# A change to a kernel

A Trainium2 kernel in Tile. Each change is traced through the code before it is run; then its result is given, and at the end why.

## The inputs

From the reference program:

~~~python
D_MODEL = 1024
BATCH = 1
SEQ = 256
DEPTH = 1
CHUNK = 64
Q_BLOCK = 128
ATT_HEADS = 8
ATT_HEAD_DIM = 64
ATT_WIDTH = ATT_HEADS * ATT_HEAD_DIM
IDX_HEADS = 8
IDX_DIM = 64
TOPK_MAX = 256
REL_BUCKETS = 32
REL_MAX_DIST = 1024
CONV_CH = 512
CONV_WIDTH = 31
N_BRANCH = 2
PEER_HEADS = 8
N_KEYS = 128
N_EXPERTS = N_KEYS * N_KEYS
PEER_QDIM = 256
PEER_HALF = PEER_QDIM // 2
PEER_TOPK = 16
PEER_TOKEN_BLOCK = 128
PLE_DIM = 256
EPS = 1e-6
IN_WIDTHS = (ATT_WIDTH, ATT_WIDTH, ATT_WIDTH, IDX_HEADS * IDX_DIM, IDX_DIM, IDX_HEADS, 2 * CONV_CH, N_BRANCH * D_MODEL)
IN_TOTAL = 3 * ATT_WIDTH + IDX_HEADS * IDX_DIM + IDX_DIM + IDX_HEADS + 2 * CONV_CH + N_BRANCH * D_MODEL
CTX_LEN = 256
GRID_W = 64
D_MIX = D_MODEL
D_CONV = D_MIX // 2
D_RWKV = D_MIX - D_CONV
RWKV_HEAD = 64
RWKV_HEADS = D_RWKV // RWKV_HEAD
W_LORA = 64
A_LORA = 64
G_LORA = 128
N_DIR = 2
D_FF = ((8 * D_MODEL // 3 + 127) // 128) * 128
PROJ = 3 * D_CONV + 3 * D_RWKV + W_LORA + A_LORA + G_LORA
def setup_inputs(seed=0):
    out = dict(first_inputs(seed))
    for name, value in second_inputs(seed + 1).items():
        if name != "x":
            out[name + "_2"] = value
    return out
def setup_inputs(seed=0):
    import zlib
    import numpy as np
    out = dict(_drawn_inputs(seed))
    spreads = {}
    factors = {'rel_bias': 3.026,
     'b_gate': 5.868,
     'q_norm_g': 3.935,
     'k_norm_g': 4.287,
     'conv_ln_b': 3.869,
     'ple_norm_g': 6.212,
     'ctx_2': 8.0,
     'c_ctx_2': 8.0,
     'ada_b_2': 4.541,
     'rw_w0_2': 3.631,
     'rw_w_up_2': 8.0,
     'rw_a0_2': 2.868,
     'rw_k_k_2': 24.172,
     'rw_k_a_2': 8.0,
     'rw_ln_g_2': 5.931,
     'rw_ln_b_2': 64.0,
     'ffn_conv_b_2': 40.77,
     'norm2_g_2': 3.113}
    for name, (base, spread) in spreads.items():
        noise = np.random.default_rng([zlib.crc32(name.encode()), seed]).standard_normal(out[name].shape)
        drawn = base * np.exp(spread * noise) if base else spread * noise
        out[name] = __import__('jax').numpy.asarray(drawn.astype(out[name].dtype))
    for name, factor in factors.items():
        out[name] = (out[name] * factor).astype(out[name].dtype)
    return out
~~~

## The kernel

This version passes the check below. Parts that the changes do not touch are left out, as marked.

~~~python
import math
from contextlib import ExitStack
from itertools import chain, cycle
import numpy as np
import concourse.bass as bass
import concourse.tile as tile
from concourse import mybir
from concourse._compat import with_exitstack
import concourse._compat as _compat
def _warn_once_fixed(msg, *args, **kwargs):
    pass
_compat.warn_once_per_call_stack = _warn_once_fixed
# ... lines 13 to 22 left out
OP = mybir.AluOpType
AX = mybir.AxisListType
PSUM = bass.MemoryType.PSUM
# ... lines 26 to 28 left out
H = 8
# ... lines 30 to 35 left out
CH = 64
HB = CH // 2
NCH = 128 // CH
NEG = -3.0e38
GONE = -3.3e38
_C = {}
_off = 0
for _n, _w in (("ident2", 64), ("chunk", NCH), ("nmb_0", 128), ("nmb_1", 128),
               ("nmx_0", 128), ("nmx_1", 128), ("mst_0", 128), ("mst_1", 128), ("min_0", 128), ("min_1", 128),
               ("ones", 1), ("iota", 50)):
    _C[_n] = (_off, _w)
    _off += _w
NCST = _off
# ... lines 49 to 64 left out
_off = 0
for _n, _w in (("ffn", D), ("final", D), ("gate", 2 * D),
               ("lng", 512)):
    _R[_n] = (_off, _w)
    _off += _w
NROW = _off
@with_exitstack
def block_kernel(ctx: ExitStack, tc: tile.TileContext, I, out):
    nc = tc.nc
    def pool(name, bufs=1, space=None, stack=ctx, side="left"):
        kw = {"reuse_waits": "tile", "side": side} if space is None else {"space": space}
        return stack.enter_context(tc.tile_pool(name=name, bufs=bufs, **kw))
    ps = pool("ps", space=PSUM)
    pers = pool("pers")
    cur = {}
    def use_stage(p, r=4, hi=0, every=0, tags=("wr",)):
        cur["w"] = (p, r, hi, every, tags)
        cur.setdefault("n", 0)
    sm = pool("sm")
    dr = pool("dr", space=DRAM)
    def bank(tag="mm", bufs=4, shape=(128, 512), name=None):
        return ps.tile(list(shape), F32, tag=tag, bufs=bufs, name=name or tag)
    def tp_bank():
        return bank("tp", 2)
    x = pers.tile([128, NT, D], F32, name="x")
    ident = pers.tile([128, 128], F32, name="ident")
    cst = pers.tile([128, NCST], F32, name="cst")
    vec = pers.tile([128, NVEC], F32, name="vec")
    nc.sync.dma_start(out=x[:, 0], in_=I["x"][:128, :])
    nc.sync.dma_start(out=ident, in_=I["ident"])
    nc.sync.dma_start(out=vec, in_=I["vec"])
    def C(n):
        o, w = _C[n]
        return cst[:, o:o + w]
# ... lines 99 to 104 stand in the diff
    sqrt0 = pers.tile([128, 1], F32, name="sqrt0")
    nc.scalar.activation(sqrt0, epsc[:, 0:1], AF.Sqrt)
    def row(p, n, tag=None, o=0, w=None, bufs=1, t=None):
        ro, rw = _R[n]
        w = w or rw
        if t is None:
            t = p.tile([128, w], F32, tag=tag or "row_" + n, name="row_" + n, bufs=bufs)
        src = I["rows"]
        nc.sync.dma_start(out=t, in_=bass.AP(tensor=src.tensor, offset=src.offset + ro + o, ap=[[0, 128], [1, w]]))
        return t
    rows4 = pers.tile([4, 512], F32, name="rows4")
    def spread(n):
        i = ROWS4.index(n)
        p = bank()
        nc.tensor.matmul(p, ident[:4, i:i + 1].to_broadcast([4, 128]), rows4, start=True, stop=True)
        return p
    def split(h, l, src):
        nc.scalar.activation(h, src, AF.Copy)
        nc.vector.tensor_tensor(l, src, h.bitcast(F32), op=OP.subtract)
    def stage(src, n=1024, to=None):
        wst, nr, nh, every, tags = cur["w"]
        cur["n"] += 1
        w = wst.tile([128, 1024], F32, tag=tags[cur["n"] % len(tags)], bufs=nr, name="wr") if to is None else to
        nc.sync.dma_start(out=w[:, :n], in_=src)
        if not nh:
            return w,
        wh, wl = [wst.tile([128, 1024], F32R, tag=i, bufs=nh, name=i) for i in ("wh", "wl")]
        nc.scalar.activation(wh[:, :n], w[:, :n], AF.Copy)
        e = nc.gpsimd if cur["n"] * every % 4 < every else nc.vector
        e.tensor_tensor(wl[:, :n], w[:, :n], wh[:, :n].bitcast(F32), op=OP.subtract)
        return wh, wl
    def parts(a, b):
        return [(a[0], b[0])] if len(a) == 1 else [(a[0], b[0]), (a[0], b[1]), (a[1], b[0])]
    def times(o, x_j, w_j, start, stop):
# ... lines 139 to 141 left out
    def lin2(X, nk, srcs, tiles, done, ncol=512, kper=2, tag="mm"):
        acc = {t: bank(tag, 4 if tag == "mm" else 2) for t in tiles}
        for s, src in enumerate(srcs):
            w = stage(src, kper * ncol)
            for j in range(kper):
                kc = s * kper + j
                w_j = [a[:, j * ncol:(j + 1) * ncol] for a in w]
                for i, t in enumerate(tiles):
                    x_j = [a[:, kc, i * 128:(i + 1) * 128] for a in X]
# ... lines 151 to 153 left out
    def lin1(X, src, T, o):
        w = stage(src)
        for kc in range(8):
            times(o, [a[:, kc * 128:(kc + 1) * 128] for a in w], [a[:, kc, :T] for a in X], kc == 0, kc == 7)
    def whole(p, tag, nk=8, T=256):
        return p.tile([128, nk, T], F32, tag=tag, name=tag),
    def hl(p, tag, nk=8, T=256):
        h = p.tile([128, nk, T], F32R, tag=tag + "h", name=tag + "h")
        l = p.tile([128, nk, T], F32R, tag=tag + "l", name=tag + "l")
        return h, l
    def transpose_into(X, src, c0, n=8, k0=0):
        for g in range(0, n, 4):
            m = min(4, n - g)
            p = tp_bank()
            for j in range(m):
                nc.tensor.transpose(p[:, j * 128:(j + 1) * 128], src[:, (g + j) * 128:(g + j + 1) * 128], ident)
            pv = p[:, :m * 128].rearrange("p (k t) -> p k t", k=m)
            nc.scalar.activation(X[0][:, k0 + g:k0 + g + m, c0:c0 + 128], pv, AF.Copy)
    def heads(a):
        return a.rearrange("p (h d) -> p h d", h=H)
    def v4(p):
        return p.rearrange("p (b t) -> p b t", b=4)
    def to_bank(src, n=4):
        p = tp_bank()
        for j in range(n):
            nc.tensor.transpose(p[:, j * 128:(j + 1) * 128], src(j), ident)
# ... lines 180 to 188 left out
    HALF = [slice(0, 512), slice(512, D)]
# ... lines 190 to 212 left out
    def diag_of(r):
        d = sm.tile([128, 128], F32, tag="diag", name="diag")
        nc.vector.tensor_scalar(d, ident, r, None, op0=OP.mult)
        return d
    def norm_T(src, g, X, c0=0, shift=None, diag=None, p_=None):
        for q in range(0, 8, 4):
            p = tp_bank()
            for j in range(4):
                b = src[:, (q + j) * 128:(q + j + 1) * 128]
                if diag is None:
                    nc.tensor.transpose(p[:, j * 128:(j + 1) * 128], b, ident)
                else:
                    nc.tensor.matmul(p[:, j * 128:(j + 1) * 128], b, diag, start=True, stop=True)
            o = [t[:, q:q + 4, c0:c0 + 128] for t in X]
            w = o[0] if len(o) == 1 else junk(p_).rearrange("p (k t) -> p k t", k=4) if p_ else None
            for k in range(4):
                pk, gk = p[:, k * 128:(k + 1) * 128], g[:, q + k:q + k + 1]
                if w is None:
                    end = nc.scalar.activation(o[0][:, k], pk, AF.Copy, scale=gk).ins
# ... lines 232 to 236 left out
                elif shift is None:
                    end = nc.scalar.activation(w[:, k], pk, AF.Copy, scale=gk).ins
                else:
                    end = nc.scalar.activation(w[:, k], pk, AF.Identity, scale=gk, bias=shift[:, k:k + 1]).ins
            if w is not None and len(o) == 2:
                if q:
                    end = nc.scalar.activation(o[0], w, AF.Copy).ins
# ... lines 244 to 247 left out
    def halves(p, tag="hn", bufs=2):
        return [p.tile([128, 512], F32, tag=tag, name=tag, bufs=bufs) for _ in range(2)]
    mod = dr.tile([48, 128], F32, name="mod")
    scv = pers.tile([128, 8, 2], F32, name="scv")
    mcol = pers.tile([128, 2, 6, 8], F32, name="mcol")
    def ada_out(p_, j, n, products, tag):
        p = bank(tag, 4 if tag == "mm" else 2)
# ... lines 255 to 260 left out
        if part in (2, 5):
            nc.tensor.transpose(p[:4, 128:256], mcol[:, 0, part, k0:k0 + 4], ident)
            mt = p_.tile([4, 128], F32, tag="adat", name="adat")
# ... lines 264 to 269 left out
    def ada(p_, j):
        w = []
        for kp in range(4):
            w.append(p_.tile([128, 2, 512], F32, tag="wada", bufs=WADA, name="wada"))
# ... lines 274 to 278 left out
        ada_out(p_, j, 2, products, "mm")
# ... lines 280 to 290 left out
    sv = pg.tile([128, NT, H, 2, TOPK], F32, name="sv")
    si = pg.tile([128, NT, H, 2, TOPK], F32, name="si")
# ... lines 293 to 301 left out
    def subkeys_one(t, sc):
        for c in range(2):
            p = bank()
# ... lines 305 to 308 left out
            nc.scalar.activation(qp, p[:, :128], AF.Copy)
            p = bank()
            last = nc.tensor.matmul(p[:, :128], qp, sk0[:, c], start=True, stop=True).ins
            end = nc.scalar.activation(sc[:, c * 128:(c + 1) * 128], p[:, :128], AF.Copy).ins
        return last, end
    def subkeys(h):
        qp = pa.tile([128, 2, 256], F32, tag="qp", name="qp", bufs=2)
        for c in range(2):
            p = bank()
            lin1(h2T, I["w_peer_q"][2 * h + c], 256, p[:, :256])
            nc.scalar.activation(qp[:, c], p[:, :256], AF.Copy)
# ... lines 320 to 322 left out
        for t in range(NT):
            p = bank()
# ... lines 325 to 327 left out
            nc.scalar.activation(sc[t], p[:, :256], AF.Copy)
        return sc
    def best(t, h, sc):
        for c in range(2):
            s = sc[:, c * 128:(c + 1) * 128]
            iu = sm.tile([128, TOPK], U32, tag="iu", name="iu", bufs=2)
            for r in range(2):
                v8 = sv[:, t, h, c, r * 8:(r + 1) * 8]
                nc.vector.max(out=v8, in_=s)
                nc.vector.max_index(out=iu[:, r * 8:(r + 1) * 8], in_max=v8, in_values=s)
                if r == 0:
                    nc.vector.match_replace(out=s, in_to_replace=v8, in_values=s, imm_value=GONE)
# ... lines 340 to 349 left out
    def pairs(t, h, eng):
        cs = pg.tile([128, NCAND], F32, tag="cs", name="cs", bufs=2)
        ci = pg.tile([128, NCAND], F32, tag="ci", name="ci", bufs=2)
        for dst, src in ((cs, sv), (ci, si)):
            a, b = src[:, t, h, 0], src[:, t, h, 1]
            for o, i, m, w in strips:
                eng.tensor_tensor(dst[:, o:o + m * w].rearrange("p (m w) -> p m w", m=m),
                                  a[:, i:i + m, None].to_broadcast([128, m, w]),
                                  b[:, None, :w].to_broadcast([128, m, w]), op=OP.add)
        return cs, ci
    def route(t, h, cs, ci, early=0):
# ... lines 361 to 363 left out
        for r in range(2):
            v8 = ts[:, r * 8:(r + 1) * 8]
            nc.vector.max(out=v8, in_=cs)
            nc.vector.max_index(out=tj[:, r * 8:(r + 1) * 8], in_max=v8, in_values=cs)
            if r == 0:
                nc.vector.match_replace(out=cs, in_to_replace=v8, in_values=cs, imm_value=GONE)
# ... lines 370 to 372 left out
        for e0, e1 in ((0, early), (early, TOPK)) if early else ((0, TOPK),):
            n = e1 - e0
            oh = pg.tile([128, TOPK, NCAND], F32, tag="oh", name="oh")[:, :n]
            nc.vector.tensor_tensor(oh, C("iota")[:, None, :].to_broadcast([128, n, NCAND]),
                                    tjf[:, e0:e1, None].to_broadcast([128, n, NCAND]), op=OP.is_equal)
            nc.vector.tensor_tensor(oh, oh, ci[:, None, :].to_broadcast([128, n, NCAND]), op=OP.mult)
            nc.vector.tensor_reduce(ef[:, e0:e1], oh, op=OP.add, axis=AX.X)
            done = nc.vector.tensor_copy(eidx[t, h][:, e0:e1], ef[:, e0:e1]).ins
        return ts, done
    def weigh(t, h, ts, _=None):
# ... lines 383 to 389 left out
    with ExitStack() as st:
# ... lines 391 to 401 left out
        def load_bias(t):
            S = 128 * (t + 1)
            b = p1.tile([128, H, S], F32, tag="bias", name="bias", bufs=1)
            a = brd[:, :]
            nc.sync.dma_start(out=b, in_=bass.AP(tensor=a.tensor, offset=a.offset + 128 - t * 128,
                                                 ap=[[1, 128], [512, H], [1, S]]))
# ... lines 408 to 421 left out
        def head_norm_T(dst, gcol):
            def done(t, p):
# ... lines 424 to 426 left out
                nc.vector.tensor_reduce(ss, sq.rearrange("p (h d) -> p h d", h=H), op=OP.add, axis=AX.X)
                r = rstd_of(sm, ss, 8, 1.0 / 64, epsc[:, 0:1], "rstd8")
                qn = p1.tile([128, 512], F32, tag="qn", name="qn", bufs=2)
                nc.vector.tensor_tensor(qn.rearrange("p (h d) -> p h d", h=H),
                                        p.rearrange("p (h d) -> p h d", h=H),
                                        r[:, :, None].to_broadcast([128, H, 64]), op=OP.mult)
                tr = tp_bank()
                for j in range(4):
                    nc.tensor.transpose(tr[:, j * 128:(j + 1) * 128], qn[:, j * 128:(j + 1) * 128], ident)
                nc.scalar.activation(dst[:, :, t * 128:(t + 1) * 128], tr.rearrange("p (k t) -> p k t", k=4),
                                     AF.Copy, scale=gcol)
            return done
        def qi_done(t, p):
            qn = p1.tile([128, 512], F32, tag="qn", name="qn", bufs=2)
            nc.scalar.activation(qn, p, AF.Copy)
            tr = tp_bank()
            for j in range(4):
                nc.tensor.transpose(tr[:, j * 128:(j + 1) * 128], qn[:, j * 128:(j + 1) * 128], ident)
            nc.vector.tensor_copy(qiT[:, :, t * 128:(t + 1) * 128], tr.rearrange("p (k t) -> p k t", k=4))
        def ki_done(t, p):
            ki = p1.tile([128, 128], F32, tag="ki", name="ki")
            nc.scalar.activation(ki, p[:, :128], AF.Copy)
            nc.vector.tensor_copy(wi[:, t], p[:, 128:136])
            tr = tp_bank()
            nc.tensor.transpose(tr[:, :128], ki, ident)
            nc.scalar.activation(kiT[:, t * 128:(t + 1) * 128], tr[:, :128], AF.Copy)
        W = I["w_att"]
        both = [0, 1]
# ... lines 455 to 457 left out
        def index(t):
            S = 128 * (t + 1)
            score = p1.tile([128, 256], F32, tag="score", name="score", bufs=1)
            for g in range(2):
                for s in range(2):
                    p = bank("ac", 2)
                    for b in range(2):
                        nc.tensor.matmul(p[:, b * S:(b + 1) * S],
                                         qiT[s * 64:(s + 1) * 64, 2 * g + b, t * 128:(t + 1) * 128],
                                         kiT[s * 64:(s + 1) * 64, :S], start=True, stop=True)
                    rl = p1.tile([128, 512], F32, tag="rl", name="rl", bufs=2)
                    nc.scalar.activation(rl[:, :2 * S], p[:, :2 * S], AF.Relu)
                    for b in range(2):
                        h = 2 * (2 * g + b) + s
                        r = rl[:, b * S:(b + 1) * S]
                        if h == 0:
                            nc.vector.tensor_scalar(score[:, :S], r, wi[:, t, 0:1], None, op0=OP.mult)
                        else:
                            nc.vector.scalar_tensor_tensor(score[:, :S], r, wi[:, t, h:h + 1], score[:, :S],
                                                           op0=OP.mult, op1=OP.add)
            nc.vector.scalar_tensor_tensor(score[:, :S], score[:, :S], idx_scale, vis[:, t, :S],
                                           op0=OP.mult, op1=OP.add)
            work = p1.tile([128, 256], F32, tag="work", name="work", bufs=1)
            m8 = sm.tile([128, 8], F32, tag="m8", name="m8", bufs=2)
            cur = score
            for _ in range(8):
                nc.vector.max(out=m8, in_=cur[:, :S])
                nc.vector.match_replace(out=work[:, :S], in_to_replace=m8, in_values=cur[:, :S], imm_value=GONE)
                cur = work
            negm = p1.tile([128, 256], F32, tag="negm", name="negm", bufs=2)
            nc.vector.tensor_tensor(negm[:, :S], work[:, :S], score[:, :S], op=OP.is_equal)
            nc.vector.tensor_scalar(negm[:, :S], negm[:, :S], -1.0e30, None, op0=OP.mult)
            NM[t] = negm
        def attention(t):
            S = 128 * (t + 1)
            load_bias(t)
            negm = NM[t]
            lg = p1.tile([128, H, S], F32, tag="lg", name="lg")
            for g in range(2):
                for s in range(2):
                    p = bank("ac", 2)
                    for b in range(2):
                        h = 2 * (2 * g + b) + s
                        o = p[:, b * S:(b + 1) * S]
                        nc.tensor.matmul(o, flip, bias[t][:, h], start=True, stop=False)
                        nc.tensor.matmul(o, qT[s * 64:(s + 1) * 64, 2 * g + b, t * 128:(t + 1) * 128],
                                         kT[s * 64:(s + 1) * 64, 2 * g + b, :S], start=False, stop=True)
                    nc.vector.tensor_tensor(lg[:, 4 * g + s:4 * g + s + 3:2, :],
                                            p[:, :2 * S].rearrange("p (s k) -> p s k", s=2),
                                            negm[:, None, :S].to_broadcast([128, 2, S]), op=OP.add)
            nmx = sm.tile([128, 8], F32, tag="nmx", name="nmx")
            nc.vector.tensor_reduce(nmx, lg, op=OP.max, axis=AX.X, negate=True)
            se = sm.tile([128, 8], F32, tag="se", name="se")
            for h in range(H):
                nc.scalar.activation(lg[:, h], lg[:, h], AF.Exp, bias=nmx[:, h:h + 1], accum_out=se[:, h:h + 1])
            nc.vector.reciprocal(se, se)
            po = bank("ac", 2)
            for h in range(H):
                tr = tp_bank()
                for j in range(t + 1):
                    nc.tensor.transpose(tr[:, j * 128:(j + 1) * 128], lg[:, h, j * 128:(j + 1) * 128], ident)
                pT = p1.tile([128, 256], F32, tag="pT", name="pT", bufs=2)
                nc.scalar.activation(pT[:, :S], tr[:, :S], AF.Copy)
                for j in range(t + 1):
                    nc.tensor.matmul(po[:, h * 64:(h + 1) * 64], pT[:, j * 128:(j + 1) * 128],
                                     vt[:, j, h * 64:(h + 1) * 64], start=j == 0, stop=j == t)
            ot = p1.tile([128, 512], F32, tag="qn", name="ot", bufs=2)
            nc.vector.tensor_tensor(ot.rearrange("p (h d) -> p h d", h=H), po.rearrange("p (h d) -> p h d", h=H),
                                    se[:, :, None].to_broadcast([128, H, 64]), op=OP.mult)
# ... lines 527 to 532 stand in the diff
        nc.sync.dma_start(out=vis, in_=I["vis"])
        flip = p1.tile([128, 128], F32, name="flip")
        nc.sync.dma_start(out=flip, in_=I["flip"])
        qg8 = p1.tile([128, 1], F32, name="qg8")
        nc.vector.tensor_scalar(qg8, V1("qg"), 0.125, None, op0=OP.mult)
        for t in range(NT):
            index(t)
        ohb = p1.tile([32, 512], F32, tag="sq", name="ohb", bufs=2)
        nc.sync.dma_start(out=ohb, in_=I["oh"])
        rb = p1.tile([32, 8], F32, name="rb")
        nc.sync.dma_start(out=rb, in_=I["rel_bias"])
        pb = bank()
        nc.tensor.matmul(pb[:8, :], rb, ohb, start=True, stop=True)
        brel = p1.tile([8, 512], F32, tag="qn", name="brel", bufs=2)
        nc.vector.tensor_copy(brel, pb[:8, :])
        brd = dr.tile([8, 512], F32, name="brd")
        nc.sync.dma_start(out=brd, in_=brel)
        u = p1.tile([128, 4, TAPS - 1 + 256], F32, tag="u", name="u")
        nc.vector.memset(u[:, :, :TAPS - 1], 0.0)
        for j in range(4):
            p = bank()
            lin1(hT, I["w_glu"][2 * j], 256, p[:, :256])
            lin1(hT, I["w_glu"][2 * j + 1], 256, p[:, 256:])
            sg = pA.tile([128, 256], F32, tag="sg", name="sg", bufs=2)
            nc.scalar.activation(sg, p[:, 256:], AF.Sigmoid)
            nc.vector.tensor_tensor(u[:, j, TAPS - 1:], p[:, :256], sg, op=OP.mult)
        lin2(hT, 8, [W[4 * 0 + s] for s in range(4)], both, head_norm_T(qT, qg8))
        lin2(hT, 8, [W[4 * 1 + s] for s in range(4)], both, head_norm_T(kT, V1("kg")))
        lin2(hT, 8, [W[4 * 2 + s] for s in range(4)], both,
             lambda t, p: nc.scalar.activation(vt[:, t], p, AF.Copy))
        for t in range(NT):
            attention(t)
        sc2 = scv.rearrange("p k s -> p (k s)")
        nc.scalar.activation(sc2, V("c"), AF.Sigmoid)
# ... lines 567 to 583 left out
        pm = bank()
        for j in range(4):
            nc.tensor.matmul(pm[:, :256], mean, yc[:, j], start=j == 0, stop=j == 3)
        nc.vector.tensor_tensor(yc, yc, pm[:, None, :256].to_broadcast([128, 4, 256]), op=OP.subtract)
        sqc = p1.tile([128, 4, 256], F32, tag="u", name="sqc")
        nc.scalar.activation(sqc, yc, AF.Square)
        pm = bank()
# ... lines 591 to 595 left out
        nc.vector.tensor_tensor(yc, yc, rc[:, None, :].to_broadcast([128, 4, 256]), op=OP.mult)
# ... lines 597 to 605 left out
        for n in range(2):
            sl = slice(n * 512, (n + 1) * 512)
# ... lines 608 to 626 left out
        def add_out(t, tag):
            for n in range(2):
                p = bank(tag, 4 if tag == "mm" else 2)
# ... lines 630 to 668 left out
    def experts(t, h, pacc):
        last = h == H - 1 and t == NT - 1
# ... lines 671 to 673 left out
        for g, width in groups:
# ... lines 675 to 690 left out
            for n in range(width):
                nc.scalar.activation(dg_[:, n:n + 1], dots[:, n:n + 1], AF.Copy,
# ... lines 693 to 695 left out
            if h == H - 1 and g == groups[-1 - last][0]:
# ... lines 697 to 699 left out
            for n in range(g, g + width):
# ... lines 701 to 703 left out
                if n in to_pe and not (h == H - 1 and n >= TOPK - 2):
                    dg = pg.tile([128, 128], F32, tag="dg", name="dg", bufs=2)
                    nc.scalar.activation(dg, ident, AF.Copy, scale=c)
                    for q in range(2):
                        nc.tensor.matmul(pacc[q], dg, v[:, q * 512:(q + 1) * 512],
                                         start=first and n == to_pe[0], stop=h == H - 1 and n == TOPK - 4)
                else:
                    for q in HALF if last and n == TOPK - 1 else [slice(0, D)]:
# ... lines 712 to 719 left out
    for t in range(NT):
# ... lines 721 to 723 left out
        pacc = [bank("ac", 2) for _ in range(2)]
        for h in range(H):
# ... lines 726 to 731 left out
            else:
                for g in range(h + 1 if h else 0, min(h + 2, H)):
                    with tc.issue_after(unit_end[H + g - LEAD]):
                        weigh(1, g, *route(1, g, *pairs(1, g, nc.gpsimd)))
            unit_end.append(experts(t, h, pacc))
            if t == 0:
                if h == 0:
                    sc01 = pe.tile([128, 256], F32, tag="sc0", name="sc01")
                    subkeys_one(1, sc01)
                    best(1, 0, sc01)
                if h == ADA:
                    for j in range(4):
                        ada(pa, j)
                for g in AHEAD.get(h, ()):
                    best(1, g, sc[g][1])
    sA.close()
    def ada_row(p_, j):
        acc = p_.tile([128, 512], F32, tag="acc", name="acc")
        yield
        for kp in range(4):
            w = p_.tile([128, 1024], F32, tag="wada", bufs=2, name="wada")
            nc.sync.dma_start(out=w, in_=I["ada"][4 * j + kp])
            for jj in range(2):
                kc = 2 * kp + jj
                wv, c = w[:, jj * 512:(jj + 1) * 512], scv[:, kc, 0:1]
                if kc == 0:
                    nc.scalar.activation(acc, wv, AF.Copy, scale=c)
                else:
                    nc.vector.scalar_tensor_tensor(acc, wv, c, acc, op0=OP.mult, op1=OP.add)
            yield
        def products(p, b):
            nc.tensor.matmul(p, acc[:, b * 128:(b + 1) * 128], C("ones"), start=True, stop=True)
        ada_out(p_, j, 1, products, "ac")
    def mrow(p, part, tag):
        t = p.tile([128, D], F32, tag=tag, name=tag)
# ... lines 767 to 777 stand in the diff
        wT = p_.tile([65, T], F32, tag="wT", name="wT")
        aT_ = p_.tile([65, T], F32, tag="aT", name="aT")
        nc.vector.memset(wT[64:65, :], 1.0)
        nc.vector.memset(aT_[64:65, :], 1.0)
        nc.scalar.activation(wT[:64, :], p[:64, :T], AF.Tanh)
        nc.scalar.activation(aT_[:64, :], p[64:, :T], AF.Copy)
        gT = None
        if need_g:
            p = bank()
            lin1(X, I["w_lora"][1], T, p[:, :T])
            gT = p_.tile([128, T], F32, tag="gT", name="gT")
            nc.scalar.activation(gT, p[:, :T], AF.Sigmoid)
        return wT, aT_, gT
    def norm_kk(p_, k, kk, sfx=""):
        sq = p_.tile([128, 512], F32, tag="e" + sfx, name="sq", bufs=2)
        nc.vector.tensor_tensor(kk, k, spread("kk"), op=OP.mult)
        nc.scalar.activation(sq, kk, AF.Square)
        ss = sm.tile([128, 8], F32, tag="ss8", name="ss8", bufs=2)
        nc.vector.tensor_reduce(ss, heads(sq), op=OP.add, axis=AX.X)
        nc.vector.tensor_scalar(ss, ss, 1e-24, None, op0=OP.max)
        r = sm.tile([128, 8], F32, tag="rstd8", name="rstd8", bufs=2)
        nc.scalar.activation(r, ss, AF.Sqrt)
        nc.vector.reciprocal(r, r)
        nc.vector.tensor_tensor(heads(kk), heads(kk), r[:, :, None].to_broadcast([128, H, 64]), op=OP.mult)
        return kk
    def scan_local(p_, d, wT, aT_, c0, k, v, kk, r, out, sfx=""):
        def t512(tag, bufs=1):
            return p_.tile([128, 512], F32, tag=tag + sfx, name=tag, bufs=bufs)
        def t4(tag, bufs=1):
            return t512(tag, bufs).rearrange("p (b t) -> p b t", b=4)
        up = []
        for i in range(2):
            u_ = t512("hat", 2)
            nc.sync.dma_start(out=u_[:65], in_=I["lora_up"][d, :, i])
            up.append(u_[:65])
        p = bank()
        nc.tensor.matmul(p, wT[:, c0:c0 + 128], up[0], start=True, stop=True)
        sg = t512("sg")
        nc.scalar.activation(sg, p, AF.Sigmoid)
        p = bank()
        nc.tensor.matmul(p, aT_[:, c0:c0 + 128], up[1], start=True, stop=True)
        a = t512("a")
        nc.scalar.activation(a, p, AF.Sigmoid)
        yield
        kd = t512("kd")
# ... lines 823 to 826 left out
        for b in range(4):
            nc.tensor.matmul(pw[:, b * NCH:(b + 1) * NCH], sg[:, b * 128:(b + 1) * 128], C("chunk"),
                             start=True, stop=True)
        wC = sm.tile([128, 4, NCH], F32, tag="wC", name="wC", bufs=2)
        nc.scalar.activation(wC.rearrange("p b c -> p (b c)"), pw[:, :4 * NCH], AF.Exp, scale=-DECAY)
        def cumul(mask):
            p = bank()
            nc.tensor.matmul(p, C(mask), sg, start=True, stop=True)
            return p
        def ex(p, sign):
            e = t512("e", 2)
            nc.scalar.activation(e, p, AF.Exp, scale=sign * DECAY)
            return e
        def featT(src, tag, eng):
            p = to_bank(lambda j: src[:, j * 128:(j + 1) * 128])
            o = t4(tag)
            if eng == 0:
                nc.scalar.activation(o, v4(p), AF.Copy)
            else:
                nc.vector.tensor_copy(o, v4(p))
            return o
        pI = cumul(f"min_{d}")
        e = ex(pI, 1)
        bh = t512("hat", 2)
        nc.vector.tensor_tensor(bh, a, e, op=OP.mult)
        bT = featT(bh, "bT", 1)
        kh = t512("hat", 2)
        nc.gpsimd.tensor_tensor(kh, kd, e, op=OP.mult)
        kT_ = featT(kh, "kT", 0)
        yield
        if r is not None:
            e = ex(pI, -1)
            rt = t512("hat", 2)
            nc.vector.tensor_tensor(rt, r, e, op=OP.mult)
            rT = featT(rt, "rT", 1)
            yield
        e = t512("e", 2)
        nc.vector.tensor_tensor(e, pI, sg, op=OP.subtract)
        nc.scalar.activation(e, e, AF.Exp, scale=-DECAY)
        R = p_.tile([128, 2, 512], F32, tag="R" + sfx, name="R")
        nc.vector.tensor_tensor(R[:, 0], kk, e, op=OP.mult)
        KT = featT(R[:, 0], "KT", 0)
        yield
        e = ex(cumul(f"mst_{1 - d}"), -1)
        kW, nbW = t512("kW"), t512("nbW")
        nc.gpsimd.tensor_tensor(kW, kd, e, op=OP.mult)
        nc.vector.scalar_tensor_tensor(nbW, a, -1.0, e, op0=OP.mult, op1=OP.mult)
        yield
        X = p_.tile([128, 2, 512], F32, tag="X" + sfx, name="X")
        RQ = y = None
        if r is not None:
            RQ = t4("RQ")
            y = t512("yl")
        cyc = {("q", 0): [("q", 5 if sfx else 4)], ("q", 1): [("e", 2), ("hat", 2), ("sg", 1), ("e", 2), ("hat", 2)],
               ("T", 0): [("T", 3)], ("T", 1): [("kd", 1), ("a", 1), ("KT", 1)]}
        def parity(par):
            o = par * 64
            cnt = {"q": 0, "T": 0}
            def tb(kind):
# ... lines 886 to 954 stand in the diff
            yield
# ... lines 956 to 970 stand in the diff
        MN = []
        for c in range(NCH):
            MN.append(t4("q", 5 if sfx else 4))
            rs = slice(c * CH, (c + 1) * CH)
            dW = p_.tile([128, 4, 64], F32, tag="dW" + sfx, name="dW")
            nc.gpsimd.tensor_tensor(dW, C("ident2")[:, None, :].to_broadcast([128, 4, 64]),
                                    wC[:, :, c:c + 1].to_broadcast([128, 4, 64]), op=OP.mult)
            p = bank()
            for h in range(H):
                o, b = (h % 2) * 64, h // 2
                hs = slice(h * 64, (h + 1) * 64)
                nc.tensor.matmul(p[o:o + 64, b * 128:b * 128 + 64], X[rs, 0, hs], nbW[rs, hs],
                                 start=True, stop=True)
                q = p[o:o + 64, b * 128 + 64:(b + 1) * 128]
                nc.tensor.matmul(q, kW[rs, hs], v[rs, hs], start=True, stop=False)
                nc.tensor.matmul(q, nbW[rs, hs], X[rs, 1, hs], start=False, stop=True)
            nc.vector.tensor_tensor(MN[c][:, :, :64], v4(p)[:, :, :64], dW, op=OP.add)
            nc.scalar.activation(MN[c][:, :, 64:], v4(p)[:, :, 64:], AF.Copy)
            yield
        out += [MN, RQ, y]
    def together(*gens):
        gens = list(gens)
        while gens:
            for g in list(gens):
                if next(g, gens) is gens:
                    gens.remove(g)
            yield
    def run(*gens):
        for _ in together(*gens):
            pass
    def scan(*args, **kw):
        o = []
        run(scan_local(*args, o, **kw))
        return o
    def scan_state(p_, d, P, MN, RQ=None, y=None, out=None, tag="tp"):
        order = range(NCH) if d == 0 else range(NCH - 1, -1, -1)
        py = [bank(tag, 4 if tag == "mm" else 2) for _ in range(2)] if RQ is not None else None
        for c in order:
            if RQ is not None:
                for h in range(H):
                    o, b = (h % 2) * 64, h // 2
                    nc.tensor.matmul(py[h % 2][c * CH:(c + 1) * CH, b * 64:(b + 1) * 64],
                                     RQ[o:o + 64, b, c * CH:(c + 1) * CH], P[o:o + 64, b], start=True, stop=True)
            Pn = p_.tile([128, 4, 64], F32, tag=f"P{d}", name="P", bufs=2)
            if P is None:
                nc.gpsimd.tensor_copy(Pn, MN[c][:, :, 64:])
            else:
                p = bank()
                for h in range(H):
# ... lines 1020 to 1025 left out
            yield
        if RQ is not None:
# ... lines 1028 to 1039 left out
    with ExitStack() as st:
# ... lines 1041 to 1049 left out
        wT, aT_, _ = lora(pr, hcT, 256, False)
        for j, o in ((4, kc_), (5, vc_)):
            lin2(hcT, 8, [W2[4 * j + s] for s in range(4)], both,
                 lambda t, p, o=o: nc.scalar.activation(o[:, t], p, AF.Copy))
    with ExitStack() as st:
# ... lines 1055 to 1057 left out
        for d in range(2):
            P = None
            for t in ((0, 1), (1, 0))[d]:
                MN, _, _ = scan(px, d, wT, aT_, t * 128, kc_[:, t], vc_[:, t], kk_[t], None)
# ... lines 1062 to 1070 left out
    MN_d = [dtile(f"MN{c}", (128, 512)) for c in range(NCH)]
# ... lines 1072 to 1077 left out
    def front(t, pq, then):
        es = [pr.tile([128, 512], F32, tag=n, name="ple_e") for n in ("e", "cc")]
        if t == 0:
# ... lines 1081 to 1083 left out
            def ple(n):
                def done(t_, p):
                    e = es[n] if t_ == 0 else pr.tile([128, 512], F32, tag="s", name="ple_e")
                    nc.scalar.activation(e, p, AF.Copy)
# ... lines 1088 to 1095 left out
        X = whole(pq, "X", T=128)
        with tc.issue_after(norm_T(x[:, t], V("ple"), X)):
# ... lines 1098 to 1100 left out
        for n in range(2):
# ... lines 1102 to 1111 left out
            lin2(X, 8, [I["w_ple_gate"][4 * n + s] for s in range(4)], [t], done)
# ... lines 1113 to 1115 left out
        X = whole(pr, "Xh", T=128)
# ... lines 1117 to 1119 left out
        norm_end[t] = norm_T(x[:, t], g_x, X, 0, s_x, diag, pq)
        wT, aT_, gT = lora(pr, X, 128, True)
        gup = pr.tile([128, 512], F32, tag="s", name="gup")
        nc.sync.dma_start(out=gup, in_=I["g_up"])
        p = bank()
        nc.tensor.matmul(p, gT, gup, start=True, stop=True)
        gg = pr.tile([128, 512], F32, tag="e", name="gg")
        nc.scalar.activation(gg, p, AF.Copy)
# ... lines 1128 to 1131 left out
        def proj(j, done):
            lin2(X, 8, [W2[4 * j + s] for s in range(4)], [t], done)
        def cp(o):
            return lambda t_, p: nc.scalar.activation(o, p, AF.Copy)
# ... lines 1136 to 1140 left out
        proj(4, cp(k))
        proj(5, cp(v))
        proj(3, cp(r))
        def rest():
            cc = pr.tile([128, 512], F32, tag="cc", name="cc")
            u_ = pr.tile([128, 512], F32, tag="e", name="u_")
            proj(1, cp(cc))
            yield
            proj(2, lambda t_, p: nc.vector.tensor_tensor(u_, p, cc, op=OP.mult))
            yield
            featT_out(u_, U_d[t])
            yield
            cbs = pr.tile([128, 512], F32, tag="cc", name="cbs")
            proj(0, cp(cbs))
            yield
            featT_out(cbs, CB_d[t])
            yield
# ... lines 1158 to 1161 left out
            nc.vector.tensor_reduce(s8, heads(bo), op=OP.add, axis=AX.X)
            b2 = pr.tile([128, 512], F32, tag="s", name="b2")
            nc.vector.tensor_tensor(heads(b2), heads(v), s8[:, :, None].to_broadcast([128, H, 64]), op=OP.mult)
            nc.vector.tensor_tensor(b2, b2, spread("lnb"), op=OP.add)
            nc.sync.dma_start(out=BO_d[t], in_=b2)
            yield
# ... lines 1168 to 1174 left out
    def scans0(rest, kk, k, v, r, wT, aT_):
        n = 0
        def go(g):
            nonlocal n
            for _ in g:
# ... lines 1180 to 1182 left out
        with ExitStack() as st:
            pq = pool("ps0", stack=st)
            norm_kk(pq, k, kk)
            for d in range(2):
                o, P = [], []
                go(scan_local(pq, d, wT, aT_, 0, k, v, kk, r, o))
                MN, RQ, y = o
                if d == 1:
                    for c in range(NCH):
                        nc.sync.dma_start(out=MN_d[c], in_=flat(MN[c]))
                    nc.sync.dma_start(out=RQ_d, in_=flat(RQ))
                else:
                    go(scan_state(pq, d, state[d], MN, RQ, y, out=P))
# ... lines 1196 to 1198 left out
    class Early:
        names = ("e", "hat", "sg", "a", "kd", "bT", "kT", "rT", "KT", "R")
        tags = tuple(n + d for n in names for d in "01")
        def __init__(self, early):
            self.early, self.late = early, None
            for d in "10":
                for n in self.names:
                    w = 1024 if n == "R" else 512
                    early.tile([128, w], F32, tag=n + d, name=n, bufs=2 if n in ("e", "hat") else 1)
        def tile(self, *args, **kw):
            return (self.early if kw["tag"] in self.tags else self.late).tile(*args, **kw)
    def backward(pq, kk, k, v, r, wT, aT_, ys):
        o, P = [], []
        yield from scan_local(pq, 1, wT, aT_, 0, k, v, kk, r, o, sfx="1")
        yield from scan_state(pq, 1, state[1], *o, out=P)
        nc.gpsimd.tensor_copy(ys[1], o[2])
        B = back
        yield from scan_state(pq, 1, P[0], [v4(b_) for b_ in B[:NCH]], v4(B[NCH]), ys[0])
    def forward(pq, kk, k, v, r, wT, aT_, ys):
        o = []
        yield from scan_local(pq, 0, wT, aT_, 0, k, v, kk, r, o, sfx="0")
        yield from scan_state(pq, 0, state[0], *o, tag="mm")
# ... lines 1221 to 1237 left out
    two = Early(pool("ps1", stack=st))
    norm_kk(two, k, kk, "1")
    scans = [f(two, kk, k, *feats, ys) for f in (backward, forward)]
    for _ in range(4):
# ... lines 1242 to 1251 left out
    for b_, src in zip(back, MN_d + [RQ_d]):
# ... lines 1253 to 1262 left out
    two.late = pool("ps2", stack=sR, side="right")
    fill = chain(*[ada_row(px, j) for j in range(4, 12)])
    for _ in range(BACK):
        next(scans[0])
    steps = 0
    while next(scans[1]) != "solved":
        next(scans[0], None)
        with tc.issue_after(norm_end[1]):
            for _ in range(FILL):
# ... lines 1272 to 1310 left out
    def group_norm(t):
        y = yy[:, t * 512:(t + 1) * 512]
        s8 = sm.tile([128, 8], F32, tag="ss8", name="s8", bufs=2)
        nc.vector.tensor_reduce(s8, heads(y), op=OP.add, axis=AX.X)
        nc.vector.tensor_scalar(s8, s8, 1.0 / 64, None, op0=OP.mult)
        nc.vector.tensor_tensor(heads(y), heads(y), s8[:, :, None].to_broadcast([128, H, 64]), op=OP.subtract)
# ... lines 1317 to 1319 left out
        nc.vector.tensor_reduce(s8, heads(sq), op=OP.add, axis=AX.X)
        r8 = rstd_of(sm, s8, 8, 1.0 / 64, epsc[:, 1:2], "rstd8")
        nc.vector.tensor_tensor(heads(y), heads(y), r8[:, :, None].to_broadcast([128, H, 64]), op=OP.mult)
# ... lines 1323 to 1327 left out
    po = {(t, n): bank("ac", 2) if t == 0 else bank() for t in range(NT) for n in range(2)}
# ... lines 1329 to 1350 left out
    pd = {(t, n): (bank("ac", 2) if n == 0 else bank("tp", 2)) for t in range(NT) for n in range(2)}
    fw = V("fw").rearrange("p (j k) -> p j k", j=NFF)
    fb = V("fb")
    def up(j):
        p = bank()
# ... lines 1356 to 1380 left out
    def down(jobs):
        ws = []
        for i, (j, *_) in enumerate(jobs):
            use_stage(pw if i < 3 else w5, 3, 3, every=3)
            ws.append(stage(I["ffn_down"][j]))
        for t in range(NT):
            for (j, *aa), w in zip(jobs, ws):
# ... lines 1388 to 1416 left out
def _cols(v):
    return np.ascontiguousarray(v.reshape(-1, 128).T)
def _constants():
    f = np.float32
    c = np.zeros((128, NCST), f)
    def put(n, a):
        o, w = _C[n]
        c[:, o:o + w] = a
    i = np.arange(128)
    put("ident2", (i[:, None] % 64) == np.arange(64)[None, :])
    s, t = i[:, None], i[None, :]
    same = (s // CH) == (t // CH)
    lo, up = [s <= t, s >= t], [s < t, s > t]
    put("chunk", (i[:, None] // CH) == np.arange(NCH)[None, :])
    half = (s // HB) == (t // HB)
    for d in range(2):
        put(f"nmb_{d}", -1.0 * (half & up[d]))
        put(f"nmx_{d}", -1.0 * (same & ~half & up[d]))
        put(f"mst_{d}", 1.0 * (same & up[d]))
        put(f"min_{d}", 1.0 * (same & lo[d]))
# ... lines 1437 to 1448 left out
def host_arrays(inp):
# ... lines 1450 to 1452 left out
    A["ident"] = np.eye(128, dtype=f)
    A["cst"], A["oh"], A["vis"], A["flip"] = _constants()
# ... lines 1455 to 1475 left out
    put("cw", g["conv_w"][0][:, 0, :].T.reshape(4, 128, TAPS).transpose(1, 0, 2))
# ... lines 1477 to 1479 left out
    put("sw", g["conv_a_w_2"][0].T.reshape(4, 128, 3).transpose(1, 0, 2))
    put("fw", g["ffn_conv_w_2"][0].reshape(9, -1).T.reshape(NFF, 128, 9).transpose(1, 0, 2))
# ... lines 1482 to 1498 left out
    A["pT"] = g["p"][0, 0].T.reshape(2, 128, 256).transpose(1, 0, 2)
# ... lines 1500 to 1513 left out
def kernel(**inputs):
# ... lines 1515 to 1518 left out
    for name, a in host_arrays(inputs).items():
        arrays["in_" + name] = a
        args[name] = nc.dram_tensor("in_" + name, a.shape, mybir.dt.from_np(a.dtype), kind="ExternalInput").ap()
    out = nc.dram_tensor("out_0", (256, D), F32, kind="ExternalOutput").ap()
# ... lines 1523 to 1526 left out
~~~

## The check

Each version is built for the chip and then run in the instruction-level simulator with its race detector on. The run must end, and the outputs must be finite and agree with the reference within bounds. A version can fail by a data race, a semaphore race, a deadlock, NaN or inf, wrong values, a read of memory that it has not written, or a refusal by the build. The simulator fills memory that was never written with NaN and refuses most reads of bytes that still belong to an earlier tile. Tile gives a tile its slot at its first write; tiles of one tag take their slots in the order in which the code first writes them, while other ready work may be reordered; a deadlock over slots is found when the kernel is built.

## Change 1, to the kernel above

~~~diff
--- before.py
+++ after.py
@@ -99,6 +99,13 @@
     def V(n):
         o, w = _V[n]
         return vec[:, o:o + w]
+    cmask = pers.tile([128, 8, CH], F32, name="cmask")
+    def chunk_masks():
+        o, _ = _C["nmb_0"]
+        a = cst[:, o:o + 1024].rearrange("p (m t) -> p m t", m=8)
+        for c in range(NCH):
+            r = slice(c * CH, (c + 1) * CH)
+            nc.gpsimd.tensor_copy(cmask[r], a[r, :, r])
     epsc = pers.tile([128, 2], F32, name="epsc")
     nc.vector.memset(epsc[:, 0:1], EPS)
     nc.vector.memset(epsc[:, 1:2], GN_EPS)
@@ -527,6 +534,7 @@
             transpose_into(aT, ot, t * 128, n=4)
         lin2(hT, 8, [W[4 * 3 + s] for s in range(4)], both, qi_done)
         nc.sync.dma_start(out=cst, in_=I["cst"])
+        chunk_masks()
         nc.sync.dma_start(out=rows4, in_=I["rows4"])
         lin2(hT, 8, [I["w_kw"][s] for s in range(2)], both, ki_done, ncol=136, kper=4)
         vis = p1.tile([128, NT, 256], F32, name="vis")
@@ -767,11 +775,23 @@
         a = mod[:, :]
         nc.sync.dma_start(out=t, in_=bass.AP(tensor=a.tensor, offset=a.offset + part * D, ap=[[0, 128], [1, D]]))
         return t
-    def mm4(lhs, rhs):
+    ROWS = [slice(c * CH, (c + 1) * CH) for c in range(NCH)]
+    def mm8(lhs, rhs, w=CH):
         p = bank()
         for b in range(4):
-            nc.tensor.matmul(p[:, b * 128:(b + 1) * 128], lhs(b), rhs(b), start=True, stop=True)
+            l, r = lhs(b), rhs(b)
+            for c in ROWS:
+                nc.tensor.matmul(p[c, b * w:(b + 1) * w], l[c], r[c], start=True, stop=True)
         return p
+    def mm8f(lhs, rhs):
+        p = bank()
+        for b in range(4):
+            l, r = lhs(b), rhs(b)
+            for c in ROWS:
+                nc.tensor.matmul(p[c, b * CH:(b + 1) * CH], l[:, c], r[:, c], start=True, stop=True)
+        return p
+    def v8(p):
+        return p[:, :4 * CH].rearrange("p (b t) -> p b t", b=4)
     def lora(p_, X, T, need_g):
         p = bank()
         lin1(X, I["w_lora"][0], T, p[:, :T])
@@ -886,69 +906,76 @@
                 l = cyc[kind, par]
                 tag, bufs = l[cnt[kind] % len(l)]
                 cnt[kind] += 1
-                return t4(tag, bufs)
+                return t512(tag, bufs)
+            def tc8(kind):
+                return v8(tb(kind))
+            def small(tag):
+                return p_.tile([128, 4, CH], F32, tag=f"{tag}{par}{sfx}", name=tag)
             def f(T_):
                 return lambda b: T_[o:o + 64, b, :]
             def blk(T_):
                 return lambda b: T_[:, b]
             def hd(b):
                 return slice((2 * b + par) * 64, (2 * b + par + 1) * 64)
-            def msk(n):
-                return C(n)[:, None, :].to_broadcast([128, 4, 128])
-            def masked(o_, p, n, neg=False):
+            def msk(n, d_):
+                i = 2 * ("nmb", "nmx", "mst", "min").index(n) + d_
+                return cmask[:, i:i + 1].to_broadcast([128, 4, CH])
+            def masked(o_, p, n, d_, neg=False):
                 if neg:
-                    nc.vector.scalar_tensor_tensor(o_, v4(p), -1.0, msk(n), op0=OP.mult, op1=OP.mult)
+                    nc.vector.scalar_tensor_tensor(o_, v8(p), -1.0, msk(n, d_), op0=OP.mult, op1=OP.mult)
                 else:
-                    nc.vector.tensor_tensor(o_, v4(p), msk(n), op=OP.mult)
+                    nc.vector.tensor_tensor(o_, v8(p), msk(n, d_), op=OP.mult)
                 return o_
             def cp(p):
-                o_ = tb("q")
+                o_ = tc8("q")
+                nc.scalar.activation(o_, v8(p), AF.Copy)
+                return o_
+            def cpw(p):
+                o_ = v4(tb("q"))
                 nc.scalar.activation(o_, v4(p), AF.Copy)
                 return o_
-            Eb = masked(tb("q"), mm4(f(KT), f(bT)), f"nmb_{1 - d}")
-            p = mm4(f(bT), f(KT))
-            ET = masked(tb("T"), p, f"nmb_{d}")
-            yield
-            E2 = cp(mm4(blk(ET), blk(Eb)))
-            E2T = cp(mm4(blk(Eb), blk(ET)))
-            T1 = tb("T")
-            nc.gpsimd.tensor_tensor(T1, ET, ident[:, None, :].to_broadcast([128, 4, 128]), op=OP.add)
-            LT = masked(t4(f"LT{par}"), p, f"nmx_{d}")
-            yield
-            E4 = cp(mm4(blk(E2T), blk(E2)))
-            E4T = cp(mm4(blk(E2), blk(E2T)))
-            yield
-            AkT = masked(t4(f"AkT{par}"), mm4(f(kT_), f(KT)), f"mst_{d}")
-            p = mm4(blk(E2), blk(T1))
-            T2 = tb("T")
-            nc.vector.tensor_tensor(T2, v4(p), T1, op=OP.add)
-            E8 = cp(mm4(blk(E4T), blk(E4)))
-            yield
-            p = bank()
-            for b in range(4):
-                nc.tensor.matmul(p[:, b * 64:(b + 1) * 64], AkT[:, b], v[:, hd(b)], start=True, stop=True)
-            nc.scalar.activation(heads(R[:, 1])[:, par:H:2], p[:, :256].rearrange("p (b d) -> p b d", b=4), AF.Copy)
+            Eb = masked(tc8("q"), mm8f(f(KT), f(bT)), "nmb", 1 - d)
+            p = mm8f(f(bT), f(KT))
+            ET = masked(tc8("T"), p, "nmb", d)
+            yield
+            E2 = cp(mm8(blk(ET), blk(Eb)))
+            E2T = cp(mm8(blk(Eb), blk(ET)))
+            T1 = tc8("T")
+            nc.gpsimd.tensor_tensor(T1, ET, C("ident2")[:, None, :].to_broadcast([128, 4, CH]), op=OP.add)
+            LT = masked(small("LT"), p, "nmx", d)
+            yield
+            E4 = cp(mm8(blk(E2T), blk(E2)))
+            E4T = cp(mm8(blk(E2), blk(E2T)))
+            yield
+            AkT = masked(small("AkT"), mm8f(f(kT_), f(KT)), "mst", d)
+            p = mm8(blk(E2), blk(T1))
+            T2 = tc8("T")
+            nc.vector.tensor_tensor(T2, v8(p), T1, op=OP.add)
+            E8 = cp(mm8(blk(E4T), blk(E4)))
+            yield
+            p = mm8(blk(AkT), lambda b: v[:, hd(b)])
+            nc.scalar.activation(heads(R[:, 1])[:, par:H:2], v8(p), AF.Copy)
             for Ek in (E4, E8):
                 T1 = T2
-                p = mm4(blk(Ek), blk(T1))
-                T2 = tb("T")
-                nc.vector.tensor_tensor(T2, v4(p), T1, op=OP.add)
+                p = mm8(blk(Ek), blk(T1))
+                T2 = tc8("T")
+                nc.vector.tensor_tensor(T2, v8(p), T1, op=OP.add)
                 yield
             T1 = T2
-            w = cp(mm4(blk(E8), blk(T1)))
-            yield
-            p = mm4(blk(E8), blk(w))
-            T2 = tb("T")
-            nc.vector.tensor_tensor(T2, v4(p), T1, op=OP.add)
-            yield
-            U1 = cp(mm4(blk(T2), lambda b: R[:, :, hd(b)]))
-            yield
-            Z = cp(mm4(blk(LT), blk(U1)))
+            w = cp(mm8(blk(E8), blk(T1)))
+            yield
+            p = mm8(blk(E8), blk(w))
+            T2 = tc8("T")
+            nc.vector.tensor_tensor(T2, v8(p), T1, op=OP.add)
+            yield
+            U1 = cpw(mm8(blk(T2), lambda b: R[:, :, hd(b)], 128))
+            yield
+            Z = cpw(mm8(blk(LT), blk(U1), 128))
             yield
             if r is not None:
-                arb = masked(t4(f"LT{par}"), mm4(f(bT), f(rT)), f"min_{d}", neg=True)
-                ark = masked(t4(f"AkT{par}"), mm4(f(kT_), f(rT)), f"min_{d}")
-            p = mm4(blk(T2), blk(Z))
+                arb = masked(small("LT"), mm8f(f(bT), f(rT)), "min", d, neg=True)
+                ark = masked(small("AkT"), mm8f(f(kT_), f(rT)), "min", d)
+            p = mm8(blk(T2), blk(Z), 128)
             for i in range(2):
                 nc.vector.tensor_tensor(heads(X[:, i])[:, par:H:2], v4(p)[:, :, i * 64:(i + 1) * 64],
                                         U1[:, :, i * 64:(i + 1) * 64], op=OP.add)
@@ -956,15 +983,17 @@
             if r is not None:
                 p = bank()
                 for b in range(4):
-                    nc.tensor.matmul(p[o:o + 64, b * 128:(b + 1) * 128], X[:, 0, hd(b)], arb[:, b],
-                                     start=True, stop=True)
+                    for c in ROWS:
+                        nc.tensor.matmul(p[o:o + 64, b * 128 + c.start:b * 128 + c.stop], X[c, 0, hd(b)], arb[c, b],
+                                         start=True, stop=True)
                 nc.vector.tensor_tensor(RQ[o:o + 64], v4(p)[o:o + 64], rT[o:o + 64], op=OP.add)
                 p = bank()
                 for b in range(4):
-                    q = p[:, b * 64:(b + 1) * 64]
-                    nc.tensor.matmul(q, ark[:, b], v[:, hd(b)], start=True, stop=False)
-                    nc.tensor.matmul(q, arb[:, b], X[:, 1, hd(b)], start=False, stop=True)
-                nc.scalar.activation(heads(y)[:, par:H:2], p[:, :256].rearrange("p (b d) -> p b d", b=4), AF.Copy)
+                    for c in ROWS:
+                        nc.tensor.matmul(p[c, b * 64:(b + 1) * 64], ark[c, b], v[c, hd(b)], start=True, stop=False)
+                    for c in ROWS:
+                        nc.tensor.matmul(p[c, b * 64:(b + 1) * 64], arb[c, b], X[c, 1, hd(b)], start=False, stop=True)
+                nc.scalar.activation(heads(y)[:, par:H:2], v8(p), AF.Copy)
                 yield
         yield from together(parity(0), parity(1))
         yield "solved"
~~~

### Trace

1. The hunks in order.
- Hunk 1: new `pers` tile `cmask` [128, 8, 64] F32 and `chunk_masks()`, two GpSimd copies from `cst`.
- Hunk 2: calls `chunk_masks()` right after the DMA into `cst`.
- Hunk 3: `mm4` is replaced by `mm8`, `mm8f` and the view `v8`. Each takes one "mm" bank (bufs=4) and issues 8 matmuls per call, split by `ROWS`.
- Hunk 4: `parity` moves to compact [128, 4, 64] views. `tb` returns flat tiles, `small` makes the LT/AkT tags at [128, 4, 64], masks come from `cmask`, and `ident` becomes `C("ident2")`.
- Hunk 5: the RQ and y products are split per chunk, each inside one `bank()`.

2. Is `cmask` correct and written before its first read? The eight masks follow `nmb_0` at offset 66, 128 columns each, in the order nmb_0, nmb_1, nmx_0, nmx_1, mst_0, mst_1, min_0, min_1. So 66..1090 gives m=8, t=128.
`i = 2 * index + d_` gives nmb_1 → 1, nmx_0 → 2, mst_1 → 5, min_1 → 7, which matches that order.
Trip c=0 copies `a[0:64, :, 0:64]` and trip c=1 copies `a[64:128, :, 64:128]`, the diagonal blocks, covering all 128 partitions. Both operands are SBUF, legal for GpSimd, and the two copies touch disjoint partitions. They follow `dma_start(out=cst, ...)` in program order, and the readers come much later in `scan_local`.

3. Space. `cmask` adds 8·64·4 = 2 KiB per partition for the whole kernel. Each LT/AkT tag shrinks from 2 KiB to 1 KiB, four tags per `sfx`. The pool totals depend on lines left out, so no sum can be formed.
The tag names: `t4(f"LT{par}")` gave "LT"+par+sfx, and `small` gives `f"{tag}{par}{sfx}"`, the same string. These tags are not in `Early.tags`, so they go to `late` as before. The order of `tb` calls and of `yield`s is unchanged, so the slot rotation of "q" and "T" is the same.

4. `mm8f`, trip b=0. For par=0, `l = KT[0:64, 0, :]`. c=0 gives `l[:, 0:64]`, `r[:, 0:64]` into `p[0:64, 0:64]`. c=1 gives `l[:, 64:128]`, `r[:, 64:128]` into `p[64:128, 0:64]`.
Both operands start at partition `o` for all eight matmuls, so this is one row tile and two column tiles. The Trainium skill, "PSUM — Partial Sum Buffer", says different column tiles may use one bank on disjoint partitions. The last trip b=3 writes columns 192..256, so `v8(p)` (columns 0..256) is fully written. The values equal the diagonal blocks that the old masks kept.

5. `mm8`, trip b=0. c=0 reads `l[0:64]`, `r[0:64]` and writes `p[0:64, 0:w]`. c=1 reads `l[64:128]`, `r[64:128]` and writes `p[64:128, 0:w]`.
These are two row tiles in one bank. Is that a collision? Row tile 0 always writes quadrants 0-1 and row tile 64 always writes quadrants 2-3, for every b up to 3. The collision measured for two row tiles is on one bank × quadrant, and these share none. The stricter per-bank wording of the vendor guide leaves a doubt, kept as a lesser suspicion.
Values: the old operands were block-diagonal, and `lhsT.T @ rhs` of block-diagonal matrices is the per-block product. With w=128, `R[:, :, hd(b)]` sliced by `[c]` is [64, 2, 64], 128 columns, and b=3 ends at column 512, one bank. `cpw` reads `v4(p)`, all written. `ident2` is `(i % 64) == j`, the compact identity.

6. PSUM lifetime of `p = mm8f(f(bT), f(KT))`: it is read for ET, then after two further `mm8` banks for LT. The number of `bank()` calls between is as before. The inline AkT·v product becomes one `mm8`, still one bank.

7. The y product in hunk 5, trip b=0: start c=0 into `p[0:64, 0:64]`, start c=1 into `p[64:128, 0:64]`, then the two `start=False` matmuls.
Does the second start clear the first group's written-bits? A start clears the bank only on the quadrants it writes, here 2-3, so the group on 0-1 keeps its bits and accumulates. Trip b=1 clears bits after the b=0 groups have finished, and the data stays. Row tiles map to quadrants as in step 5.

8. The RQ product in hunk 5:
`nc.tensor.matmul(p[o:o + 64, b * 128 + c.start:b * 128 + c.stop], X[c, 0, hd(b)], arb[c, b], start=True, stop=True)`.
For par=0, b=0: c=0 reads partitions 0..63 and writes `p[0:64, 0:64]`. c=1 reads partitions 64..127 and writes `p[0:64, 64:128]`. Trip b=1 writes columns 128..192 from row tile 0 and 192..256 from row tile 64. Trip b=3 writes 384..448 and 448..512. For par=1 the same holds on `p[64:128]`.
The output partitions are fixed by `o`, while the operand start partition alternates 0, 64, 0, 64. So two row tiles write the same bank and the same two quadrants, back to back, 64 fp32 columns each.
The Trainium skill, "TensorE: Matmul & The Clock Gate", states that the row tile follows the operands' start partition and that matmuls in distinct row groups run concurrently, a few nanoseconds apart. Program-order start and finish therefore does not keep them apart.
The Trainium skill, "PSUM — Partial Sum Buffer", states that two TensorE writes from different row tiles of one tiling mode into one bank × quadrant raise the collision error at four or more columns, and that software must synchronise them.

9. Does any line separate them? `p = bank()` is one tile for all eight matmuls. Their columns are disjoint, so no data dependency links c=0 to c=1, and Tile gives two TensorE instructions queue order only. No `add_manual_dep` or wait stands in the loop. The old line used `X[:, 0, hd(b)]` over all 128 partitions, a single row tile.
The unchanged code avoids this pattern: `scan_state` gives each row tile its own bank with `py[h % 2]`, and the MN loop keeps one `rs` per `bank()`. The new loop has no such separation, so this is an unordered same-bank pair of writes.

10. When is it reached? Only under `if r is not None`. The context scans pass `None` and skip it. `scans0` calls `scan_local(pq, d, wT, aT_, 0, k, v, kk, r, o)`, so parity 0 of d=0 meets it. The arithmetic itself is right: all 512 columns of `p[o:o + 64]` are written, and off-diagonal blocks of `arb` were zero before.

11. Remaining operands. `masked` reads one PSUM input and one SBUF broadcast on VectorE, which is legal. The GpSimd add reads `ET` and `cst`, both SBUF from partition 0. The upper 256 columns of `tc8` tiles are never read through `v8`.

12. Weighing. Values, masks, written-bits and slot order hold. The certain fault is the RQ loop of step 8: two row tiles into one bank × quadrant with nothing between them. The per-bank doubt of step 5 would come earlier, in the context scan, and is of the same kind. A refusal for space or a builder check on this pattern is possible but is not shown by the printed lines. The forecast is a PSUM bank conflict reported as a data race.

Verdict before the run: it fails with a data race (chance of passing: 17 in 100).

### Result

The version failed with a data race.

~~~text
PsumBankConflict: PSUM bank conflict (core 0): PE WRITE(mm_9000) and the earlier PE WRITE(mm_9000) both use PSUM bank 4, partitions 0-31, and nothing orders them: the earlier instruction is PE instruction #2897 and engine PE is only synchronized with PE instructions through #2870. PSUM collision: two Tensor Engine matmuls from different row tiles (stationary operands at SBUF partitions 0 and 64, tiling mode 64x64) write the same PSUM bank quadrant (partitions 0-63 and 0-63) without ordering. The PE array runs different row tiles of one tiling mode concurrently; on trn2 this is NRT error 1004 (PSUM_COLLISION) at 4 or more fp32 columns per matmul and silently wrong sums at 1-2 columns.
Prior Instruction I-9001 :  PE Matmult out=[dt.float32@mm_9000_set:[[512, 64], [1, 64]]] in=[dt.float32@LT_8934_set:[[256, 64], [1, 64]], dt.float32@X_8520_set:[[1024, 64], [1, 64]]] start_tensor_calc=True stop_tensor_calc=True tile_size=(64, 64) tile_position=(0, 0) 
Current Instruction I-9002 :  PE Matmult out=[dt.float32@mm_9000_set+64:[[512, 64], [1, 64]]] in=[dt.float32@LT_8934_set+16384:[[256, 64], [1, 64]], dt.float32@X_8520_set+65536:[[1024, 64], [1, 64]]] start_tensor_calc=True stop_tensor_calc=True tile_size=(64, 64) tile_position=(64, 0) 
~~~

## Trying a fix

Step 8 found this fault: `mm_9000` is its RQ bank at b=0, `LT_8934` is `arb`, and I-9001 and I-9002 are c=0 and c=1, at columns 0 and 64. Each row tile needs its own bank; queue order cannot separate them.

~~~diff
--- before.py
+++ after.py
@@ -982,10 +982,10 @@
             yield
             if r is not None:
-                p = bank()
-                for b in range(4):
-                    for c in ROWS:
-                        nc.tensor.matmul(p[o:o + 64, b * 128 + c.start:b * 128 + c.stop], X[c, 0, hd(b)], arb[c, b],
+                for c in ROWS:
+                    p = bank()
+                    for b in range(4):
+                        nc.tensor.matmul(p[o:o + 64, b * CH:(b + 1) * CH], X[c, 0, hd(b)], arb[c, b],
                                          start=True, stop=True)
-                nc.vector.tensor_tensor(RQ[o:o + 64], v4(p)[o:o + 64], rT[o:o + 64], op=OP.add)
+                    nc.vector.tensor_tensor(RQ[o:o + 64, :, c], v8(p)[o:o + 64], rT[o:o + 64, :, c], op=OP.add)
                 p = bank()
                 for b in range(4):
~~~

Each bank now receives four matmuls from one row tile, and its 256 columns go through `v8` into one 64-column chunk of every RQ block. Both chunks together fill RQ. One more "mm" bank is taken per parity, each released by its own add, so no two need be held together. The y product puts its row tiles on separate quadrants, as `mm8` does. A later numerical fault or slot wait remains possible, but seems unlikely. Chance of passing: 88 in 100.

The patched version passed the check.

The run confirms the repair in the checker; the patched version was not run on a chip. It cures the fault: each RQ bank gets one row tile, and the per-chunk split stays. "Each row tile needs its own bank" is stricter than the rule, which also allows separate quadrants of one bank, as in `mm8`, or an ordering between the writes. It gives up the single add over RQ and the alternation of chunks within a block. "Both chunks together fill RQ" holds per parity for `RQ[o:o + 64]`; both parities fill the whole. The printed code shows no other place to mend.

## Why change 1 failed

The rule that decides the case comes from the message and from the PSUM page that step 8 cites: different row tiles of one tiling mode run concurrently and must not write one bank × quadrant without ordering, even on disjoint columns. Before the change `X[:, 0, hd(b)]` spanned all 128 partitions, a single row tile. By that page a trn2 chip would be harmed too, since 64 columns per matmul is above the four at which error 1004 was measured.

The trace in hindsight. Step 8 decided it: it named the pair of row tiles on the same output partitions that the run then reported. One slip stands in step 1: `mm8` and `mm8f` each take a bank and issue 8 matmuls, but `v8` is only a view and does neither. Another stands in step 5: "the old operands were block-diagonal" does not hold for the right operands `R`, `v`, `U1` and `Z`, which are dense. The values still agree, because a block-diagonal left operand (`AkT`, `T2`, `LT`) is enough to keep the chunks apart. The doubt of step 5 (two row tiles in one bank, different quadrants) is settled for the checker only: `mm8` stands in the patched version, which passed; no run here tests the vendor's per-bank wording on a chip. The space doubt of step 3, which rested on left-out lines, is settled: the kernel built. Step 10's order of first reach also leaned partly on left-out lines.

To carry over. When a 128-partition matmul is split into chunks along the contraction, list each piece's operand start partition against its output bank and quadrants; pieces in different row tiles of one tiling mode that write the same quadrant of one bank, with nothing ordering them, can collide even on disjoint columns.
